# A change to a kernel

A Trainium2 kernel in raw Bass. Each change is traced through the code before it is run; then its result is given, and at the end why.

## The inputs

From the reference program:

~~~python
D_MODEL = 1024
BATCH = 1
SEQ = 2048
DEPTH = 1
MIX_WIDTH = D_MODEL
HGRN_WIDTH = D_MODEL // 2
HGRN_EXPAND = 128
HGRN_HEADS = HGRN_WIDTH // HGRN_EXPAND
HGRN_DV = HGRN_WIDTH // HGRN_HEADS
HGRN_CHUNK = 64
FOX_WIDTH = MIX_WIDTH - HGRN_WIDTH
FOX_HEAD_DIM = 64
FOX_HEADS = FOX_WIDTH // FOX_HEAD_DIM
Q_BLOCK = 128
D_FF = 4 * D_MODEL
NORM_EPS = 1e-6
SPLIT_SIZES = (HGRN_WIDTH, HGRN_WIDTH, HGRN_WIDTH, HGRN_WIDTH,
               FOX_WIDTH, FOX_WIDTH, FOX_WIDTH, FOX_HEADS)
IN_COLS = sum(SPLIT_SIZES)
SPLIT_POINTS = tuple(int(v) for v in np.cumsum(SPLIT_SIZES)[:-1])
kernel_name = "hymba_hgrn2_fox_hybrid"
_drawn_inputs = setup_inputs
def setup_inputs(seed: int = 0) -> dict:
    key = jax.random.key(seed)
    ks = jax.random.split(key, 12)
    f32 = jnp.float32
    x = jax.random.normal(ks[0], (BATCH, SEQ, D_MODEL), f32)
    lower_bounds = 0.1 * jax.random.normal(ks[1], (DEPTH, HGRN_WIDTH), f32)
    norm1_w = 1.0 + 0.02 * jax.random.normal(ks[2], (DEPTH, D_MODEL), f32)
    w_in = jax.random.normal(ks[3], (DEPTH, D_MODEL, IN_COLS), f32) * D_MODEL ** -0.5
    fox_f_bias = jax.random.uniform(ks[4], (DEPTH, FOX_HEADS), f32, minval=0.0, maxval=3.0)
    q_norm_w = 1.0 + 0.02 * jax.random.normal(ks[5], (DEPTH, FOX_HEAD_DIM), f32)
    k_norm_w = 1.0 + 0.02 * jax.random.normal(ks[6], (DEPTH, FOX_HEAD_DIM), f32)
    hgrn_norm_w = 1.0 + 0.02 * jax.random.normal(ks[7], (DEPTH, HGRN_DV), f32)
    w_out = jax.random.normal(ks[8], (DEPTH, MIX_WIDTH, D_MODEL), f32) * MIX_WIDTH ** -0.5
    norm2_w = 1.0 + 0.02 * jax.random.normal(ks[9], (DEPTH, D_MODEL), f32)
    w_up = jax.random.normal(ks[10], (DEPTH, D_MODEL, D_FF), f32) * D_MODEL ** -0.5
    w_down = jax.random.normal(ks[11], (DEPTH, D_FF, D_MODEL), f32) * D_FF ** -0.5
    return {"x": x, "lower_bounds": lower_bounds, "norm1_w": norm1_w, "w_in": w_in,
            "fox_f_bias": fox_f_bias, "q_norm_w": q_norm_w, "k_norm_w": k_norm_w,
            "hgrn_norm_w": hgrn_norm_w, "w_out": w_out, "norm2_w": norm2_w,
            "w_up": w_up, "w_down": w_down}
def setup_inputs(seed=0):
    import zlib
    import numpy as np
    out = dict(_drawn_inputs(seed))
    spreads = {}
    factors = {'q_norm_w': 8.0, 'k_norm_w': 8.0, 'hgrn_norm_w': 6.681, 'norm2_w': 3.372}
    for name, (base, spread) in spreads.items():
        noise = np.random.default_rng([zlib.crc32(name.encode()), seed]).standard_normal(out[name].shape)
        drawn = base * np.exp(spread * noise) if base else spread * noise
        out[name] = __import__('jax').numpy.asarray(drawn.astype(out[name].dtype))
    for name, factor in factors.items():
        out[name] = (out[name] * factor).astype(out[name].dtype)
    return out
~~~

## The kernel

This version passes the check below. Parts that the changes do not touch are left out, as marked.

~~~python
from contextlib import ExitStack
import concourse.bass as bass
from concourse import mybir
F32 = mybir.dt.float32
F32R = mybir.dt.float32r
ALU = mybir.AluOpType
ACT = mybir.ActivationFunctionType
AX = mybir.AxisListType
P = 128
BANK = 512
S = 2048
DM = 1024
DT = DM // P
TT = S // P
HH = 4
# ... lines 16 to 19 left out
NT = 5
# ... lines 21 to 28 left out
def wait_alone(eng, sem, value, passed):
    eng.wait_ge(sem, value)
    eng.sem_inc(passed, 1)
# ... lines 32 to 38 left out
def constants(nc, ctx, inp):
    def sb(name, shape, dt=F32):
        return ctx.enter_context(nc.sbuf_tensor(name, shape, dt))
    c = {
        "ident": sb("ident", [P, P]),
# ... lines 44 to 47 left out
        "lb": sb("lb", [P, HH]),
        "one_minus_lb": sb("one_minus_lb", [P, HH]),
# ... lines 50 to 57 left out
    lb_work = sb("lb_work", [P, 3, HH])
    with nc.Block() as block:
# ... lines 60 to 68 left out
        def _(pool):
# ... lines 70 to 73 left out
            nc.gpsimd.memset(c["ident"][:], 0.0).then_inc(pool_step, 1)
            pool.wait_ge(pool_step, 1)
            nc.gpsimd.affine_select(out=c["ident"][:], in_=c["ident"][:], compare_op=ALU.not_equal, fill=1.0,
# ... lines 77 to 79 left out
        def _(dve):
# ... lines 81 to 92 left out
            nc.vector.tensor_scalar(c["one_minus_lb"][:], c["lb"][:], -1.0, 1.0, ALU.mult, ALU.add).then_inc(lb_step, 1)
            dve.wait_ge(lb_step, 5)
        @block.scalar
        def _(act):
            act.wait_ge(lb_step, 1)
            nc.scalar.activation(lb_work[:, 1, :], lb_work[:, 0, :], ACT.Exp).then_inc(act_step, 1)
# ... lines 99 to 102 left out
def project(nc, ctx, c, inp, tok_out, ch_out):
# ... lines 104 to 109 left out
    def sem(name):
        return ctx.enter_context(nc.semaphore("p_" + name))
    x_in = [sem(f"x_in{k}") for k in range(2)]
    raw_in = [sem(f"raw_in{k}") for k in range(NRAW)]
    stored = [sem(f"stored{k}") for k in range(4)]
    first_in = [sem(f"first_in{k}") for k in range(DT // 2)]
    w1_in, ff_in, squared, rstd_step, scaled, tp_ready = (sem(n) for n in ("w1_in", "ff_in", "squared", "rstd_step", "scaled", "tp_ready"))
    ht_hi_done, ht_lo_done, w_hi_done, w_lo_done, w_used = (sem(n) for n in ("ht_hi", "ht_lo", "w_hi", "w_lo", "w_used"))
    ffw_hi_done, ffw_lo_done, w1_scaled = sem("ffw_hi"), sem("ffw_lo"), sem("w1_scaled")
    acc_ready, banks_free, act_out, summed, qk_rstd, dve_step = (
        sem(n) for n in ("acc_ready", "banks_free", "act_out", "summed", "qk_rstd", "dve_step"))
    with ExitStack() as own:
        def sb(name, shape, dt=F32):
            return own.enter_context(nc.sbuf_tensor("p_" + name, shape, dt))
# ... lines 124 to 135 left out
        acc = own.enter_context(nc.psum_tensor("p_acc", [P, 4, BANK], F32))
# ... lines 137 to 150 left out
        def piece_beside(ch, i, j):
            return [8 * (ch + 1) + 4 * (i - 2) + j] if isinstance(i, int) and ch + 1 < CH else []
        @block.sync
        def _(sp):
# ... lines 155 to 171 left out
            for ch in range(CH):
                def body(i, j, last):
# ... lines 174 to 180 left out
                    if ch < NT:
                        dst = tok_out[ch, 4 * i + j]
                    else:
                        dst = ch_out[ch - NT, i, :, j * BANK:(j + 1) * BANK]
                    sp.dma_start(dst, stage[:, j, :]).then_inc(stored[j], 16)
# ... lines 186 to 192 left out
        def _(pool):
            steps = [0]
            def tile_rstd(t, slot):
                pool.wait_ge(squared, 2 * t + 2)
                nc.gpsimd.tensor_tensor(rstd[:, slot:slot + 1], ss[:, slot, 0:1], ss[:, slot, 1:2],
                                        ALU.add).then_inc(rstd_step, 1)
                pool.wait_ge(rstd_step, 3 * t + 1)
                nc.gpsimd.tensor_tensor(rstd[:, slot:slot + 1], rstd[:, slot:slot + 1], c["eps_dm"][:],
                                        ALU.add).then_inc(rstd_step, 1)
# ... lines 202 to 214 left out
            for ch in range(CH):
                def body(i, j, last):
                    if ch == 0 and not (last and j >= 2):
                        tile_rstd(4 * i + j + 2, j % 2)
                    if ch in (FQ_, FK_):
                        n = 16 * (ch - 1) + 4 * i + j
                        pool.wait_ge(summed, n + 1)
                        nc.gpsimd.tensor_tensor(qrs[:, j % 2, :], qss[:, j % 2, :], c["eps_fd"][:],
                                                ALU.add).then_inc(qk_rstd, 1)
# ... lines 224 to 230 left out
        def _(act):
# ... lines 232 to 237 left out
            def tile_hi(t, slot):
                act.wait_ge(tp_ready, t + 1)
                nc.scalar.copy(ht_hi[:, :, bass.ds(t * P, P)], tpv[:, slot]).then_inc(ht_hi_done, 1)
            def cut_hi(m):
# ... lines 242 to 251 left out
                nc.scalar.copy(w_hi[:, m % NW, :], raw_piece(m)).then_inc(w_hi_done, 1)
# ... lines 253 to 262 left out
            nc.scalar.copy(ff_hi[:], ff_raw[:]).then_inc(ffw_hi_done, 1)
# ... lines 264 to 281 left out
        def _(dve):
# ... lines 283 to 293 left out
            dve.sem_inc(banks_free, 4)
# ... lines 295 to 304 left out
            for ch in range(CH):
                def body(i, j, last):
# ... lines 307 to 313 left out
                    src, dst = acc[:, j, :], stage[:, j, :]
                    if ch in (FQ_, FK_):
                        k = n - 16 * FQ_
                        dve.wait_ge(act_out, k + 1)
                        nc.vector.tensor_reduce(qss[:, j % 2, :], work[:].rearrange("p (h e) -> p h e", h=FH),
                                                AX.X, ALU.add).then_inc(summed, 1)
                    dve.wait_ge(stored[j], 16 * (4 * ch + i))
                    if ch in (V_, FV_):
                        if ch == FV_:
                            nc.vector.tensor_copy(c["ff_logit"][:, 4 * i + j, :], tp[:, j, 0:FH])
                        nc.vector.tensor_copy(dst, src).then_inc(banks_free, 1)
                    elif ch in (FQ_, FK_):
                        heads = dst.rearrange("p (h e) -> p h e", h=FH)
                        nc.vector.tensor_tensor(heads, src.rearrange("p (h e) -> p h e", h=FH),
# ... lines 328 to 333 left out
                    elif ch == G_:
                        k = n - 32
                        dve.wait_ge(act_out, 32 + n - 16 * G_ + 1)
                        nc.vector.tensor_tensor(dst, src, work[:], ALU.mult).then_inc(dve_step, 1)
                        dve.wait_ge(dve_step, 32 + n - 16 * G_ + 1)
                        nc.vector.tensor_tensor(dst.rearrange("p (h e) -> p h e", h=HH),
                                                dst.rearrange("p (h e) -> p h e", h=HH),
                                                c["hgrn_w"][:].unsqueeze(1).broadcast_to([P, HH, P]),
                                                ALU.mult).then_inc(banks_free, 1)
                    elif ch == NT:
                        nc.vector.tensor_scalar(dst, src, float(P) ** -0.5, None, ALU.mult).then_inc(banks_free, 1)
                    else:
                        dve.wait_ge(act_out, 48 + n - 16 * (CH - 1) + 1)
                        nc.vector.tensor_scalar(dst, work[:], c["one_minus_lb"][:, bass.ds(i, 1)],
                                                c["lb"][:, bass.ds(i, 1)], ALU.mult, ALU.add).then_inc(banks_free, 1)
                each_group(dve, body)
        @block.tensor
        def _(pe):
            def transpose_tile(t, slot):
                pe.wait_ge(scaled, t + 1)
                for d in range(DT):
                    last = nc.tensor.transpose(tpv[:, slot, d, :], xt[:, slot, d * P:(d + 1) * P], c["ident"][:])
                last.then_inc(tp_ready, 1)
            transpose_tile(0, 0)
            def token_major(ch, first):
                for t in range(TT):
# ... lines 360 to 366 left out
                    if isinstance(ch, int) and ch == FV_:
# ... lines 368 to 390 left out
                            m = three_pass(nc, acc[:, g, :], w_hi[:, s, col], w_lo[:, s, col], ht_hi[:, d, tok],
                                           ht_lo[:, d, tok], d == 0, d == DT - 1)
                        m.then_inc(acc_ready, 1)
            token_major(0, True)
            with pe.Fori(1, FV_) as ch:
                token_major(ch, False)
            token_major(FV_, False)
            token_major(G_, False)
            channel_major(NT)
            channel_major(NT + 1)
LV = 7
UN = BANK // P
def recurrence(nc, ctx, c, tok_in, ch_in, mix_out):
    def sem(name):
# ... lines 405 to 414 stand in the diff
            return own.enter_context(nc.sbuf_tensor("r_" + name, shape, dt))
        def ps(name, shape):
            return own.enter_context(nc.psum_tensor("r_" + name, shape, F32))
        q, f = sb("q", [P, 4, BANK]), sb("f", [P, 4, BANK])
# ... lines 419 to 425 stand in the diff
        keep = sb("keep", [P, BANK])
        mask = sb("mask", [P, LV + 1, P])
        pm = sb("pm", [P, 2, LV + 1, P])
        kdt = sb("kdt", [P, 2, P])
        state = sb("state", [P, 2, P])
        junk, oss, ors = sb("junk", [P, 2, P]), sb("oss", [P, 2]), sb("ors", [P, 2])
        mix = sb("mix", [P, 2, UN, P])
        a_ps = [ps(f"a{n}", [P, LV + 1, P]) for n in range(2)]
        kdt_ps, kdv_ps = ps("kdt_ps", [P, BANK]), ps("kdv_ps", [P, BANK])
        o_ps = [ps(f"o{n}", [P, BANK]) for n in range(2)]
        block = own.enter_context(nc.Block())
        def halves(ap, lvl):
            w = 64 >> lvl
            return ap.rearrange("p (n two w) -> p n two w", two=2, w=w)
        def each_head(eng, prologue, unit, epilogue):
# ... lines 441 to 453 stand in the diff
                sp.dma_start(q[:, u, :], ch_in[0, h, :, u * BANK:(u + 1) * BANK]).then_inc(q_in[u], 16)
                sp.dma_start(f[:, u, :], ch_in[1, h, :, u * BANK:(u + 1) * BANK]).then_inc(f_in[u], 16)
                for dst, group, done in ((v, V_, v_in), (g, G_, g_in)):
                    src = tok_in[group, u * UN:(u + 1) * UN, :, bass.ds(h * P, P)].rearrange("t p e -> p t e")
                    sp.dma_start(dst[:, u], src).then_inc(done[u], 16)
# ... lines 459 to 469 stand in the diff
                sp.wait_ge(stored[n], 16 * 2 * HH)
# ... lines 471 to 477 stand in the diff
                for lvl in range(1, LV):
                    w2 = 128 >> lvl
                    m = mask[:, lvl, :].rearrange("p (n w) -> p n w", w=w2)
                    nc.gpsimd.affine_select(out=m, in_=m, compare_op=ALU.is_ge, fill=0.0, base=0,
                                            pattern=[[-w2, P // w2], [0, w2]], channel_multiplier=1).then_inc(mask_step, 1)
                    step += 1
                    pool.wait_ge(mask_step, step)
                    nc.gpsimd.affine_select(out=m, in_=m, compare_op=ALU.is_ge, fill=0.0, base=w2 - 1,
                                            pattern=[[w2, P // w2], [0, w2]], channel_multiplier=-1).then_inc(mask_step, 1)
                    step += 1
                nc.gpsimd.tensor_copy(mask[:, LV, :], c["ident"][:]).then_inc(mask_step, 1)
# ... lines 489 to 502 stand in the diff
                    nc.gpsimd.tensor_tensor(k[:, u % 2, :], ones[:], f[:, u, :], ALU.subtract).then_inc(k_done, 1)
                    pool.wait_ge(k_done, n + 1)
                for lvl in ((), (0, 1, 2), (3, 4, 5), (6, 7))[part]:
                    pool.wait_ge(e_done, 8 * n + lvl + 1)
# ... lines 507 to 524 stand in the diff
                pool.wait_ge(osq_done, n + 1)
                pool.wait_ge(fin, n - 1 if i >= 2 else 16 * h)
# ... lines 527 to 540 stand in the diff
            def prepare(h, u, part):
                n = 4 * h + u
# ... lines 543 to 581 stand in the diff
            def prepare(h, u, part):
                n = 4 * h + u
                if part == 0:
                    dve.wait_ge(lnf_done, n + 1)
# ... lines 586 to 610 stand in the diff
                    nc.vector.tensor_tensor(dst, src, by, ALU.mult).then_inc(ql_done, 1)
            def mask_levels(h, i):
                n = 16 * h + i
                dve.wait_ge(a_ready, n + 1)
                if i >= 2:
                    dve.wait_ge(o_ready, n - 1)
                nc.vector.tensor_tensor(pm[:, i % 2], a_ps[i % 2][:], mask[:], ALU.mult).then_inc(pm_done, 1)
            def step_state(h, i):
                n = 16 * h + i
                dve.wait_ge(kdv_ready, n + 1)
                new = state[:, (i + 1) % 2, :]
                if i == 0:
                    nc.vector.tensor_copy(new, kdv_ps[:, 0:P]).then_inc(s_done, 1)
                else:
                    dve.wait_ge(s_done, n)
                    at = (i % 4) * P + P - 1
                    nc.vector.scalar_tensor_tensor(new, state[:, i % 2, :], eb[:, i // 4 % 2, at:at + 1], kdv_ps[:, 0:P],
                                                   ALU.mult, ALU.add).then_inc(s_done, 1)
            def finish(h, i):
                n = 16 * h + i
                u, ch = i // 4, i % 4
                dve.wait_ge(orstd, 2 * n + 2)
                if ch == 0:
                    dve.wait_ge(g_in[u], 16 * (h + 1))
# ... lines 635 to 658 stand in the diff
                finish(h, 15)
            each_head(dve, prologue, unit, epilogue)
        @block.tensor
        def _(pe):
            def level_products(h, i):
                n, u = 16 * h + i, i // 4
# ... lines 665 to 695 stand in the diff
                    pe.wait_ge(s_done, n)
# ... lines 697 to 703 stand in the diff
FAR = 2.0 ** 100
class Head:
    def __init__(self, n, slot, half):
        self.n, self.slot, self.half = n, slot, half
    def next(self):
        return Head(self.n + 1, 1 - self.slot, self.half + self.slot)
    def last(self):
        return Head(self.n - 1, 1 - self.slot, self.half - 1 + self.slot)
def tile_parts(i):
    n = (i + 1) * P
    if i == KB - 1:
        return [BANK] * 2 + [BANK // 2] * 4
    return [min(BANK, n - at) for at in range(0, n, BANK)]
S_RING, T_RING, LAG = 3, 4, 3
# ... lines 718 to 722 left out
def head_order(first=False, last=False, tail=False):
# ... lines 724 to 726 left out
    for g in range(1 if tail else QG):
        tg = (g - 1) % QG
        blocks = [] if first and g == 0 else blocks_of(tg)
        before = [(1, tg - 1, kb) for kb in range(4 * tg)] if g == 0 else blocks_of((g - 2) % QG)
# ... lines 731 to 734 left out
        for k, block in enumerate(blocks):
# ... lines 736 to 738 left out
            if k == LAG - 1 and before:
                work[-1].append(("copy",) + before[-1][:2])
            if k == LAG and before:
                work[-1].append(("fold",) + before[-1][:2])
        if tail:
            work += [[("product",) + block] for block in due[-LAG:]] + [[("copy",) + due[-1][:2], ("fold",) + due[-1][:2]]]
# ... lines 745 to 748 left out
        order.append(("step", g))
        done, delayed = 0, []
        scores = [(i, part) for i in range(4 * g, 4 * g + 4) for part in range(len(tile_parts(i)))]
        for k, (i, part) in enumerate(scores):
# ... lines 753 to 766 left out
def attention(nc, ctx, c, inp, tok_in, cum_dram, mix_out):
    def sem(name):
        return ctx.enter_context(nc.semaphore("a_" + name))
    names = ("bias_in", "gate_dve", "gate_act", "gate_pe", "gate_pool", "cum_stored", "consts_done", "q_in", "k_in", "v_in",
             "s_ready", "scored", "p_ready", "t_ready", "t_hi", "t_lo", "u_out", "hi_done", "k_cut", "q_cut", "v_cut",
             "pv_done", "o_copied", "fin", "recip_done")
    (bias_in, gate_dve, gate_act, gate_pe, gate_pool, cum_stored, consts_done, q_in, k_in, v_in, s_ready, scored, p_ready,
     t_ready, t_hi, t_lo, u_out, hi_done, k_cut, q_cut, v_cut, pv_done, o_copied, fin, recip_done) = (sem(n) for n in names)
    passed_dve, passed_pool, passed_sp = sem("passed_dve"), sem("passed_pool"), sem("passed_sp")
    cb_in = [sem(f"cb_in{n}") for n in range(2)]
    stored = [sem(f"stored{n}") for n in range(2)]
    with ExitStack() as own:
        def sb(name, shape, dt=F32):
            return own.enter_context(nc.sbuf_tensor("a_" + name, shape, dt))
# ... lines 781 to 799 left out
        o_ps = ps("o", [P, BANK])
        own_block = own.enter_context(ExitStack())
        def load(sp, h):
            for dst, group, done in ((kraw, FK_, k_in), (qraw, FQ_, q_in), (vraw, FV_, v_in)):
                sp.dma_start(dst[:], tok_in[group, :, :, bass.ds(h.n * FD, FD)].rearrange("t p e -> p t e")).then_inc(done, 16)
# ... lines 805 to 826 left out
        def unit_out(act, h, u, slot, ring):
            act.wait_ge(t_ready, ring + 1)
            nc.scalar.copy(unit_places(h, u)[1], t_ps[slot][:]).then_inc(u_out, 1)
        def unit_in(pe, h, u, slot):
# ... lines 831 to 835 left out
            for k, t in enumerate(tiles):
# ... lines 837 to 840 left out
        with nc.Block() as block:
# ... lines 842 to 864 left out
            def _(act):
# ... lines 866 to 868 left out
                nc.scalar.activation(gy[:], gy[:], ACT.Exp, scale=-1.0).then_inc(gate_act, 1)
# ... lines 870 to 876 left out
            def _(dve):
                xv = gx[:].rearrange("p (t h) -> p t h", h=FH)
                dve.wait_ge(bias_in, 16)
                nc.vector.tensor_tensor(xv, c["ff_logit"][:], bias[:].unsqueeze(1).broadcast_to([P, TT, FH]),
                                        ALU.add).then_inc(gate_dve, 1)
                nc.vector.tensor_copy(ident_r[:], c["ident"][:]).then_inc(consts_done, 1)
                nc.vector.tensor_tensor(fold[:], c["ident"][:, 0:FD], c["ident"][:, FD:P], ALU.add)
# ... lines 884 to 896 left out
                nc.vector.tensor_tensor_scan(gy[:], gz[:], s_ps[0][:, 0:P], 0.0, ALU.mult, ALU.add).then_inc(gate_dve, 1)
# ... lines 898 to 901 left out
                nc.vector.tensor_scalar(gz[:], gy[:], gx[:, 0:1], None, ALU.add).then_inc(gate_dve, 2)
                dve.wait_ge(gate_dve, 8)
            @block.tensor
            def _(pe):
                pe.wait_ge(gate_dve, 3)
                nc.tensor.transpose(s_ps[0][:, 0:P], gx[:], c["ident"][:]).then_inc(gate_pe, 1)
# ... lines 908 to 931 left out
        def each_head(eng, run):
            h = first_head
            run(h, FIRST, At(h, FIRST, None))
            with eng.Fori(0, (FH - 2) // 2) as m:
                for h in (Head(2 * m + 1, 1, m), Head(2 * m + 2, 0, m + 1)):
                    run(h, MIDDLE, At(h, MIDDLE, MIDDLE))
            h = Head(FH - 1, 1, FH // 2 - 1)
            run(h, LAST, At(h, LAST, MIDDLE))
            h = Head(FH, 0, FH // 2)
            run(h, TAIL, At(h, TAIL, LAST))
# ... lines 942 to 948 left out
        def _(sp):
# ... lines 950 to 952 left out
            def run(h, order, at):
# ... lines 954 to 959 left out
                if order is not FIRST:
                    b = h.last()
                    wait_alone(sp, fin, QG * h.n, passed_sp)
# ... lines 963 to 965 left out
            each_head(sp, run)
# ... lines 967 to 969 left out
        def _(pool):
# ... lines 971 to 974 left out
            each_head(pool, run)
        @block.scalar
        def _(act):
            def run(h, order, at):
                ring = blocks = products = 0
                for item in order:
                    kind, slot = item[0], (at.slot + ring) % T_RING
                    if kind == "step" and order is not FIRST:
                        act.wait_ge(fin, QG * h.n + item[1] - QG + 1)
                    elif kind == "exp":
# ... lines 985 to 988 left out
                        nc.scalar.activation(row, row, ACT.Exp, scale=-1.0, bias=low[:, i, n:n + 1],
# ... lines 990 to 993 left out
                    elif kind == "block":
# ... lines 995 to 999 left out
                        nc.scalar.copy(pt_hi[:, blocks % 4, j0:], t_ps[slot][:, j0:]).then_inc(t_hi, 1)
# ... lines 1001 to 1003 left out
                    elif kind == "copy":
                        act.wait_ge(pv_done, at.product + products)
                        act.wait_ge(t_ready, at.ring + ring)
                        nc.scalar.copy(ot[:], o_ps[:]).then_inc(o_copied, 1)
                    elif kind == "fold":
                        ring += 1
            each_head(act, run)
        @block.vector
        def _(dve):
            def run(h, order, at):
                ring = blocks = folds = s = 0
                for item in order:
                    kind, slot = item[0], (at.slot + ring) % T_RING
                    if kind == "step":
# ... lines 1018 to 1020 left out
                    elif kind == "score":
# ... lines 1022 to 1028 left out
                        nc.vector.tensor_tensor_reduce(out=p[:, i // 4 % 2, i % 4, at0:at0 + w], in0=s_ps[s % S_RING][:, 0:w],
                                                       in1=cb[:, h.slot, at0:at0 + w], scale=1.0, scalar=start,
                                                       op0=ALU.add, op1=ALU.min,
# ... lines 1032 to 1042 left out
                    elif kind == "fold":
# ... lines 1044 to 1051 left out
                        nc.vector.tensor_tensor(stage[:, o.slot, 4 * g:4 * g + 4, :],
                                                t_ps[slot][:, 0:4 * FD].rearrange("p (j e) -> p j e", e=FD),
                                                recip[:, g, :].unsqueeze(2).broadcast_to([P, 4, FD]), ALU.mult).then_inc(fin, 1)
                        ring, folds = ring + 1, folds + 1
            each_head(dve, run)
        @block.tensor
        def _(pe):
            bank_read = {"block": t_lo, "prep": u_out, "fold": fin}
# ... lines 1060 to 1090 left out
                            m = nc.tensor.transpose(t_ps[slot][:, j * P:(j + 1) * P], p[:, g % 2, j, kb * P:(kb + 1) * P], c["ident"][:])
# ... lines 1092 to 1117 left out
FT = BANK // P
CW = DM // BANK
def mix_and_mlp(nc, ctx, c, inp, mix_in, out):
# ... lines 1121 to 1125 left out
    def sem(name):
        return ctx.enter_context(nc.semaphore("m_" + name))
# ... lines 1128 to 1130 left out
    (w2_in, out_stored, w_hi_done, w_lo_done, mix_t, mt_hi_done, mt_lo_done, o_ready, added, squared, rstd_step, scaled,
     h_t, ht_hi_done, ht_lo_done, up_ready, relu_done, sq_done, u_hi_done, u_lo_done, down_ready, w2_scaled, out_hi_done,
     out_lo_done) = (sem(n) for n in names)
    out_in = [sem(f"out_in{k}") for k in range(4)]
    mix_in_done = [sem(f"mix_in{k}") for k in range(2)]
    raw_in = [sem(f"raw_in{k}") for k in range(NRAW)]
    x_in = [sem(f"x_in{k}") for k in range(HT)]
    with ExitStack() as own:
        def sb(name, shape, dt=F32):
            return own.enter_context(nc.sbuf_tensor("m_" + name, shape, dt))
# ... lines 1141 to 1148 left out
        w2 = sb("w2", [P, DM])
# ... lines 1150 to 1175 left out
        def _(sp):
            def load_piece(m, src, r):
                if not (isinstance(m, int) and m < NRAW):
                    sp.wait_ge(w_lo_done, m - NRAW + 1)
                sp.dma_start(raw[:, r, :], src).then_inc(raw_in[r], 16)
# ... lines 1181 to 1193 left out
            sp.dma_start(w2[:], bcast(inp["norm2_w"], DM)).then_inc(w2_in, 16)
            load_w_out(2)
            load_w_out(3)
            for half in range(2):
# ... lines 1198 to 1206 left out
                def chunk(f, last):
                    for k in range(8):
                        src = w_down[:, bass.ds(f * FT + k // 2, 1), k % 2 * BANK:(k % 2 + 1) * BANK]
# ... lines 1210 to 1226 left out
        def _(pool):
# ... lines 1228 to 1230 left out
            def tile_rstd(n):
                s = slice(n % 2, n % 2 + 1)
                pool.wait_ge(squared, 2 * n + 2)
                nc.gpsimd.tensor_tensor(rstd[:, s], ss[:, n % 2, 0:1], ss[:, n % 2, 1:2], ALU.add).then_inc(rstd_step, 1)
                pool.wait_ge(rstd_step, 3 * n + 1)
                nc.gpsimd.tensor_tensor(rstd[:, s], rstd[:, s], c["eps_dm"][:], ALU.add).then_inc(rstd_step, 1)
                pool.wait_ge(rstd_step, 3 * n + 2)
                nc.gpsimd.tensor_tensor(rstd[:, s], rstd[:, s], c["neg_half"][:, 0:1], ALU.pow).then_inc(rstd_step, 1)
            for half in range(2):
# ... lines 1240 to 1246 left out
                def chunk(f, last):
# ... lines 1248 to 1255 left out
        def _(act):
            def cut_hi(s, r, uses):
                act.wait_ge(raw_in[r], 16 * uses)
                nc.scalar.copy(w_hi[:, s, :], raw[:, r, :]).then_inc(w_hi_done, 1)
            def cut_out_hi(half, m):
                act.wait_ge(out_in[m // 4], 16 * (half + 1))
                nc.scalar.copy(w_hi[:, m, :], raw_out(m)).then_inc(out_hi_done, 1)
# ... lines 1263 to 1271 left out
            def mix_hi(half, t):
                n = HT * half + t
                act.wait_ge(mix_t, n + 1)
                if t >= 2:
                    act.wait_ge(o_ready, 2 * (n - 2) + 2)
                nc.scalar.copy(mt_hi[:, t % 2], mtp).then_inc(mt_hi_done, 1)
            def norm_hi(half, t):
                act.wait_ge(h_t, HT * half + t + 1)
                nc.scalar.copy(ht_hi[:, :, t * P:(t + 1) * P], htp).then_inc(ht_hi_done, 1)
            for half in range(2):
# ... lines 1282 to 1289 left out
                for t in range(HT):
                    if 1 <= t < HT - 1:
                        mix_hi(half, t + 1)
                    if t == HT - 1:
                        act.wait_ge(o_ready, 2 * HT * (half + 1) - 1)
# ... lines 1295 to 1302 left out
                act.wait_ge(o_ready, 2 * HT * (half + 1))
                def chunk(f, last):
                    for k in range(8):
# ... lines 1306 to 1316 left out
                        nc.scalar.copy(u_hi[:, k % 4, k // 4 * BANK:(k // 4 + 1) * BANK], relu[:, k % 2, :]).then_inc(u_hi_done, 1)
# ... lines 1318 to 1326 left out
        def _(dve):
# ... lines 1328 to 1337 left out
            def add(t, k, bank):
                cols = acc[:, t, k * BANK:(k + 1) * BANK]
                nc.vector.tensor_tensor(cols, cols, bank, ALU.add).then_inc(added, 1)
# ... lines 1341 to 1346 left out
            for half in range(2):
# ... lines 1348 to 1352 left out
                if half == 0:
                    dve.wait_ge(w2_in, 16)
                    nc.vector.tensor_scalar(w2[:], w2[:], float(DM) ** 0.5, None, ALU.mult).then_inc(w2_scaled, 1)
# ... lines 1356 to 1368 left out
                def chunk(f, last):
# ... lines 1370 to 1384 left out
        def _(pe):
            def turn(src, dst):
                for d in range(DT):
                    m = nc.tensor.transpose(dst[:, d, :], src[:, d * P:(d + 1) * P], c["ident"][:])
                return m
# ... lines 1390 to 1399 left out
            for half in range(2):
# ... lines 1401 to 1419 left out
                def chunk(f, last):
# ... lines 1421 to 1481 left out
~~~

## The check

Each version is built for the chip and then run in the instruction-level simulator with its race detector on. The run must end, and the outputs must be finite and agree with the reference within bounds. A version can fail by a data race, a semaphore race, a deadlock, NaN or inf, wrong values, a read of memory that it has not written, or a refusal by the build. The simulator fills memory that was never written with NaN and refuses most reads of bytes that still belong to an earlier tile. The race detector takes semaphore waits and drains, with what follows from them, as order. Queue order serves between TensorE's matmuls and transposes, except in the row-tile case below; on another engine it does not order a compute instruction's write after an earlier compute instruction's read, whatever the distance. It also counts as data races, when nothing orders them, two engines on one PSUM bank and 32-partition quadrant, reads included; two matmuls from different row tiles of one tiling mode into one bank and quadrant; and two Pool instructions in which different Q7 cores both read or both write the same 16 partitions, the cores being counted from each operand's start partition. A wait on an engine's compute instruction covers its earlier compute instructions. Most reads of SBUF or PSUM bytes last written under another tensor's name are refused, padding included.

## Change 1, to the kernel above

~~~diff
--- before.py
+++ after.py
@@ -405,10 +405,10 @@
         return ctx.enter_context(nc.semaphore("r_" + name))
     q_in, f_in, v_in, g_in = ([sem(f"{n}_in{k}") for k in range(4)] for n in "qfvg")
     stored = [sem(f"stored{k}") for k in range(2)]
-    (zeroed, mask_step, masks_done, k_done, lnf_done, b_done, eb_done, d_done, e_done, ql_done, kl_done, a_ready, pm_done,
-     asum_step, kdt_ready, kdt_done, kdv_ready, s_done, o_ready, osq_done, orstd, fin) = (sem(n) for n in (
-         "zeroed", "mask_step", "masks_done", "k_done", "lnf_done", "b_done", "eb_done", "d_done", "e_done", "ql_done",
-         "kl_done", "a_ready", "pm_done", "asum_step", "kdt_ready", "kdt_done", "kdv_ready", "s_done", "o_ready",
+    (zeroed, blank_done, mask_step, masks_done, k_done, lnf_done, b_done, eb_done, d_done, e_done, ql_done, kl_done, a_ready, pm_done,
+     kdt_ready, kdt_done, kdv_ready, s_done, o_ready, osq_done, orstd, fin) = (sem(n) for n in (
+         "zeroed", "blank_done", "mask_step", "masks_done", "k_done", "lnf_done", "b_done", "eb_done", "d_done", "e_done", "ql_done",
+         "kl_done", "a_ready", "pm_done", "kdt_ready", "kdt_done", "kdv_ready", "s_done", "o_ready",
          "osq_done", "orstd", "fin"))
     with ExitStack() as own:
         def sb(name, shape, dt=F32):
@@ -419,7 +419,7 @@
         v, g = sb("v", [P, 4, UN, P]), sb("g", [P, 4, UN, P])
         lnf, b = sb("lnf", [P, BANK]), sb("b", [P, BANK])
         eb, k = sb("eb", [P, 2, BANK]), sb("k", [P, 2, BANK])
-        e = sb("e", [P, LV + 1, BANK])
+        e = sb("e", [P, 2, LV + 1, BANK])
         ql, kl = sb("ql", [P, 2, LV, BANK]), sb("kl", [P, 2, LV, BANK])
         qb, kd = sb("qb", [P, 2, BANK]), sb("kd", [P, 2, BANK])
         ones = sb("ones", [P, BANK])
@@ -441,13 +441,25 @@
             prologue()
             with eng.Fori(0, HH - 1) as h:
                 for u in range(4):
-                    unit(h, u, True)
+                    unit(h, u)
                 epilogue(h)
             for u in range(4):
-                unit(HH - 1, u, u < 3)
+                unit(HH - 1, u)
             epilogue(HH - 1)
         def nxt(h, u, by=1):
             return h + (u + by) // 4, (u + by) % 4
+        def next_chunk(h, i):
+            if isinstance(h, int) and i == 15:
+                return None
+            return h + (i + 1) // 16, (i + 1) % 16
+        def first_parts(prepare):
+            for part in range(4):
+                prepare(0, 0, part)
+            prepare(0, 1, 0)
+        def prepare_beside(prepare, h, u, chunk):
+            by = 1 if chunk < 3 else 2
+            if not (isinstance(h, int) and u + by > 3):
+                prepare(*nxt(h, u, by), (chunk + 1) % 4)
         @block.sync
         def _(sp):
             def load(h, u):
@@ -459,11 +471,11 @@
             def prologue():
                 for u in range(3):
                     load(0, u)
-            def unit(h, u, more):
+            def unit(h, u):
                 sp.wait_ge(fin, 16 * h + 4 * u + 4)
                 dst = mix_out[u * UN:(u + 1) * UN, :, bass.ds(h * P, P)].rearrange("t p e -> p t e")
                 sp.dma_start(dst, mix[:, u % 2]).then_inc(stored[u % 2], 16)
-                if more and not (isinstance(h, int) and u > 0):
+                if not (isinstance(h, int) and u > 0):
                     load(*nxt(h, u, 3))
             each_head(sp, prologue, unit, lambda h: None)
             for n in range(2):
@@ -471,7 +483,11 @@
         @block.gpsimd
         def _(pool):
             def prologue():
-                nc.gpsimd.memset(kl[:], 0.0).then_inc(zeroed, 1)
+                pool.sem_inc(kl_done, 8)
+                nc.gpsimd.memset(kl[:, 0], 0.0).then_inc(zeroed, 1)
+                pool.wait_ge(zeroed, 1)
+                for part in range(4):
+                    prepare(0, 0, part)
                 nc.gpsimd.memset(mask[:], 1.0).then_inc(mask_step, 1)
                 pool.wait_ge(mask_step, 1)
                 step = 1
@@ -489,14 +505,13 @@
                 step += 1
                 pool.wait_ge(mask_step, step)
                 pool.sem_inc(masks_done, 1)
-                pool.wait_ge(zeroed, 1)
-                for part in range(4):
-                    prepare(0, 0, part)
+                nc.gpsimd.memset(kl[:, 1], 0.0).then_inc(zeroed, 1)
+                pool.wait_ge(zeroed, 2)
             def prepare(h, u, part):
                 n = 4 * h + u
-                if part == 0:
+                if part == 1:
                     if isinstance(n, int) and n == 0:
-                        pool.wait_ge(zeroed, 4)
+                        pool.wait_ge(blank_done, 1)
                     pool.wait_ge(f_in[u], 16 * (h + 1))
                     if not (isinstance(n, int) and n < 2):
                         pool.wait_ge(a_ready, 4 * n - 4)
@@ -507,18 +522,10 @@
                     if lvl < LV:
                         dst = halves(kl[:, u % 2, lvl, :], lvl)[:, :, 0, :]
                         src = halves(k[:, u % 2, :], lvl)[:, :, 0, :]
-                        by = halves(e[:, lvl, :], lvl)[:, :, 0, :]
+                        by = halves(e[:, u % 2, lvl, :], lvl)[:, :, 0, :]
                     else:
-                        dst, src, by = kd[:, u % 2, :], k[:, u % 2, :], e[:, LV, :]
+                        dst, src, by = kd[:, u % 2, :], k[:, u % 2, :], e[:, u % 2, LV, :]
                     nc.gpsimd.tensor_tensor(dst, src, by, ALU.mult).then_inc(kl_done, 1)
-            def add_levels(h, i):
-                n = 16 * h + i
-                pool.wait_ge(pm_done, n + 1)
-                for step, half in enumerate((4, 2, 1)):
-                    if step:
-                        pool.wait_ge(asum_step, 3 * n + step)
-                    nc.gpsimd.tensor_tensor(pm[:, i % 2, 0:half, :], pm[:, i % 2, 0:half, :],
-                                            pm[:, i % 2, half:2 * half, :], ALU.add).then_inc(asum_step, 1)
             def out_rstd(h, i):
                 n = 16 * h + i
                 s = slice(i % 2, i % 2 + 1)
@@ -527,14 +534,12 @@
                 nc.gpsimd.tensor_tensor(ors[:, s], oss[:, s], c["eps_p"][:], ALU.add).then_inc(orstd, 1)
                 pool.wait_ge(orstd, 2 * n + 1)
                 nc.gpsimd.tensor_tensor(ors[:, s], ors[:, s], c["neg_half"][:, 0:1], ALU.pow).then_inc(orstd, 1)
-            def unit(h, u, more):
+            def unit(h, u):
                 for part in range(4):
                     i = 4 * u + part
-                    add_levels(h, i)
                     if i >= 1:
                         out_rstd(h, i - 1)
-                    if more:
-                        prepare(*nxt(h, u), part)
+                    prepare_beside(prepare, h, u, part)
             each_head(pool, prologue, unit, lambda h: out_rstd(h, 15))
         @block.scalar
         def _(act):
@@ -543,39 +548,42 @@
                 if part == 0:
                     act.wait_ge(f_in[u], 16 * (h + 1))
                     nc.scalar.activation(lnf[:], f[:, u, :], ACT.Ln).then_inc(lnf_done, 1)
+                if part == 1:
                     act.wait_ge(b_done, n + 1)
                     if not (isinstance(n, int) and n < 2):
                         act.wait_ge(s_done, 4 * n - 4)
                     nc.scalar.activation(eb[:, u % 2, :], b[:], ACT.Exp).then_inc(eb_done, 1)
-                for lvl in ((0, 1, 2), (3, 4, 5, 6, 7), (), ())[part]:
+                for lvl in ((0, 1, 2), (3, 4, 5), (6, 7), ())[part]:
                     act.wait_ge(d_done, 8 * n + lvl + 1)
                     if lvl < LV:
-                        ev = halves(e[:, lvl, :], lvl)
+                        ev = halves(e[:, u % 2, lvl, :], lvl)
                         nc.scalar.activation(ev[:, :, 1, :], ev[:, :, 1, :], ACT.Exp)
                         nc.scalar.activation(ev[:, :, 0, :], ev[:, :, 0, :], ACT.Exp, scale=-1.0).then_inc(e_done, 1)
                     else:
-                        nc.scalar.activation(e[:, LV, :], e[:, LV, :], ACT.Exp, scale=-1.0).then_inc(e_done, 1)
+                        nc.scalar.activation(e[:, u % 2, LV, :], e[:, u % 2, LV, :], ACT.Exp, scale=-1.0).then_inc(e_done, 1)
+            def turned(h, i):
+                n = 16 * h + i
+                act.wait_ge(kdt_ready, n + 1)
+                if not (isinstance(n, int) and n < 2):
+                    act.wait_ge(kdv_ready, n - 1)
+                nc.scalar.copy(kdt[:, i % 2, :], kdt_ps[:, 0:P]).then_inc(kdt_done, 1)
             def square_out(h, i):
                 n = 16 * h + i
                 act.wait_ge(o_ready, n + 1)
                 act.wait_ge(orstd, 2 * (n - 1) if i >= 2 else 32 * h)
                 nc.scalar.activation(junk[:, i % 2, :], o_ps[i % 2][:, 0:P], ACT.Square,
                                      accum_out=oss[:, i % 2:i % 2 + 1]).then_inc(osq_done, 1)
-            def unit(h, u, more):
+            def unit(h, u):
                 for part in range(4):
                     i = 4 * u + part
-                    n = 16 * h + i
-                    act.wait_ge(kdt_ready, n + 1)
-                    if i >= 2:
-                        act.wait_ge(kdv_ready, n - 1)
-                    nc.scalar.copy(kdt[:, i % 2, :], kdt_ps[:, 0:P]).then_inc(kdt_done, 1)
+                    if next_chunk(h, i):
+                        turned(*next_chunk(h, i))
                     if i >= 1:
                         square_out(h, i - 1)
-                    if more:
-                        prepare(*nxt(h, u), part)
+                    prepare_beside(prepare, h, u, part)
             def prologue():
-                for part in range(4):
-                    prepare(0, 0, part)
+                first_parts(prepare)
+                turned(0, 0)
             each_head(act, prologue, unit, lambda h: square_out(h, 15))
         @block.vector
         def _(dve):
@@ -586,25 +594,25 @@
                     dve.wait_ge(eb_done, n)
                     nc.vector.tensor_tensor_scan(b[:], keep[:], lnf[:], 0.0, ALU.mult, ALU.add).then_inc(b_done, 1)
                     dve.wait_ge(b_done, n + 1)
-                for lvl in ((0, 1, 2), (3, 4, 5, 6, 7), (), ())[part]:
-                    if not (isinstance(n, int) and n < 1):
+                for lvl in ((0, 1, 2), (3, 4, 5), (6, 7), ())[part]:
+                    if not (isinstance(n, int) and n < 2):
                         dve.wait_ge(kl_done, 8 * n + lvl - 7)
                     w2 = 128 >> lvl if lvl < LV else P
                     bv = b[:].rearrange("p (n w) -> p n w", w=w2)
                     at = w2 // 2 - 1 if lvl < LV else P - 1
-                    nc.vector.tensor_tensor(e[:, lvl, :].rearrange("p (n w) -> p n w", w=w2), bv,
+                    nc.vector.tensor_tensor(e[:, u % 2, lvl, :].rearrange("p (n w) -> p n w", w=w2), bv,
                                             bv[:, :, at:at + 1].broadcast_to([P, BANK // w2, w2]),
                                             ALU.subtract).then_inc(d_done, 1)
                 for lvl in ((), (0, 1), (2, 3, 4), (5, 6, 7))[part]:
-                    if lvl == 0 and not (isinstance(n, int) and n < 2):
-                        dve.wait_ge(o_ready, 4 * n - 4)
+                    if lvl in (0, LV) and not (isinstance(n, int) and n < 2):
+                        dve.wait_ge(o_ready if lvl else a_ready, 4 * n - 4)
                     if lvl < LV:
                         dve.wait_ge(e_done, 8 * n + lvl + 1)
                         if lvl == 0:
                             dve.wait_ge(q_in[u], 16 * (h + 1))
                         dst = halves(ql[:, u % 2, lvl, :], lvl)[:, :, 1, :]
                         src = halves(q[:, u, :], lvl)[:, :, 1, :]
-                        by = halves(e[:, lvl, :], lvl)[:, :, 1, :]
+                        by = halves(e[:, u % 2, lvl, :], lvl)[:, :, 1, :]
                     else:
                         dve.wait_ge(eb_done, n + 1)
                         dst, src, by = qb[:, u % 2, :], q[:, u, :], eb[:, u % 2, :]
@@ -635,24 +643,28 @@
                     dve.wait_ge(stored[u % 2], 16 * (2 * h + u // 2))
                 nc.vector.scalar_tensor_tensor(mix[:, u % 2, ch, :], o_ps[i % 2][:, 0:P], ors[:, i % 2:i % 2 + 1],
                                                g[:, u, ch, :], ALU.mult, ALU.mult).then_inc(fin, 1)
-            def unit(h, u, more):
+            def unit(h, u):
                 for part in range(4):
                     i = 4 * u + part
                     mask_levels(h, i)
                     step_state(h, i)
                     if i >= 2:
                         finish(h, i - 2)
-                    if more:
-                        prepare(*nxt(h, u), part)
+                    prepare_beside(prepare, h, u, part)
             def prologue():
-                nc.vector.memset(ones[:], 1.0).then_inc(zeroed, 1)
-                nc.vector.memset(ql[:], 0.0).then_inc(zeroed, 1)
-                nc.vector.memset(keep[:], 1.0).then_inc(zeroed, 1)
-                dve.wait_ge(zeroed, 4)
-                nc.vector.memset(keep[:].rearrange("p (n w) -> p n w", w=P)[:, :, 0:1], 0.0).then_inc(zeroed, 1)
-                dve.wait_ge(zeroed, 5)
-                for part in range(4):
+                nc.vector.memset(ones[:], 1.0).then_inc(blank_done, 1)
+                nc.vector.memset(keep[:], 1.0).then_inc(blank_done, 1)
+                dve.wait_ge(blank_done, 2)
+                nc.vector.memset(keep[:].rearrange("p (n w) -> p n w", w=P)[:, :, 0:1], 0.0).then_inc(blank_done, 1)
+                dve.wait_ge(blank_done, 3)
+                prepare(0, 0, 0)
+                nc.vector.memset(ql[:, 0], 0.0).then_inc(blank_done, 1)
+                dve.wait_ge(blank_done, 4)
+                for part in range(1, 4):
                     prepare(0, 0, part)
+                nc.vector.memset(ql[:, 1], 0.0).then_inc(blank_done, 1)
+                prepare(0, 1, 0)
+                dve.wait_ge(blank_done, 5)
                 dve.wait_ge(masks_done, 1)
             def epilogue(h):
                 finish(h, 14)
@@ -665,31 +677,41 @@
                 t = slice(i % 4 * P, i % 4 * P + P)
                 if i % 4 == 0:
                     pe.wait_ge(ql_done, 8 * (4 * h + u) + 8)
-                    pe.wait_ge(kl_done, 8 * (4 * h + u) + 8)
+                    pe.wait_ge(kl_done, 8 * (4 * h + u) + 16)
                 if i >= 2:
                     pe.wait_ge(pm_done, n - 1)
                 for lvl in range(LV):
                     nc.tensor.matmul(a_ps[i % 2][:, lvl, :], kl[:, u % 2, lvl, t], ql[:, u % 2, lvl, t], start=True, stop=True)
                 nc.tensor.matmul(a_ps[i % 2][:, LV, :], k[:, u % 2, t], q[:, u, t], start=True, stop=True).then_inc(a_ready, 1)
+            def turn(h, i):
+                n, u = 16 * h + i, i // 4
+                if i % 4 == 0:
+                    pe.wait_ge(kl_done, 8 * (4 * h + u) + 16)
+                if not (isinstance(n, int) and n < 1):
+                    pe.wait_ge(kdt_done, n)
+                nc.tensor.transpose(kdt_ps[:, 0:P], kd[:, u % 2, i % 4 * P:(i % 4 + 1) * P],
+                                    c["ident"][:]).then_inc(kdt_ready, 1)
             def output(h, i):
                 n, u, ch = 16 * h + i, i // 4, i % 4
                 t = slice(ch * P, ch * P + P)
                 if ch == 0:
                     pe.wait_ge(v_in[u], 16 * (h + 1))
-                pe.wait_ge(asum_step, 3 * n + 3)
+                pe.wait_ge(pm_done, n + 1)
                 pe.wait_ge(fin, n - 1 if i >= 2 else 16 * h)
-                m = nc.tensor.matmul(o_ps[i % 2][:, 0:P], pm[:, i % 2, 0, :], v[:, u, ch, :], start=True, stop=i == 0)
+                for lvl in range(LV + 1):
+                    m = nc.tensor.matmul(o_ps[i % 2][:, 0:P], pm[:, i % 2, lvl, :], v[:, u, ch, :], start=lvl == 0,
+                                         stop=i == 0 and lvl == LV)
                 if i > 0:
                     pe.wait_ge(s_done, n)
                     m = nc.tensor.matmul(o_ps[i % 2][:, 0:P], qb[:, u % 2, t], state[:, i % 2, :], start=False, stop=True)
                 m.then_inc(o_ready, 1)
-            def unit(h, u, more):
+            def unit(h, u):
                 for part in range(4):
                     i = 4 * u + part
                     n = 16 * h + i
                     level_products(h, i)
-                    pe.wait_ge(kdt_done, n)
-                    nc.tensor.transpose(kdt_ps[:, 0:P], kd[:, u % 2, part * P:(part + 1) * P], c["ident"][:]).then_inc(kdt_ready, 1)
+                    if next_chunk(h, i):
+                        turn(*next_chunk(h, i))
                     if i >= 1:
                         output(h, i - 1)
                     pe.wait_ge(kdt_done, n + 1)
@@ -697,7 +719,7 @@
                     if part == 0:
                         pe.wait_ge(v_in[u], 16 * (h + 1))
                     nc.tensor.matmul(kdv_ps[:, 0:P], kdt[:, i % 2, :], v[:, u, part, :], start=True, stop=True).then_inc(kdv_ready, 1)
-            each_head(pe, lambda: None, unit, lambda h: output(h, 15))
+            each_head(pe, lambda: turn(0, 0), unit, lambda h: output(h, 15))
 KB = S // P
 QG = KB // 4
 SW = 2 * BANK
~~~

### Trace

1. Hunks, with n = 4h+u for units and c = 16h+i for chunks.
- Semaphores: `blank_done` added, `asum_step` removed.
- `e` becomes [P, 2, 8, 512], slot u%2.
- `each_head` drops `more`; `prepare_beside` runs parts 1, 2, 3 of unit n+1 at chunks 0 to 2 and part 0 of unit n+2 at chunk 3.
- SP: load guard loses `more`.
- Pool: `sem_inc(kl_done, 8)`, `kl` zeroed by slot, `k` written in part 1, `add_levels` removed.
- ACT: `eb` moved to part 1, levels regrouped, `turned` one chunk ahead.
- DVE: levels regrouped, `ql` level 0 waits on `a_ready`, `qb` on `o_ready`, memsets counted on `blank_done`.
- PE: `kl_done` waits +16, `turn` one chunk ahead, `output` sums eight `pm` levels in `o_ps`.

2. SBUF space, KiB per partition: q, f, v, g 32; lnf, b 4; eb, k 8; e 32 (was 16); ql, kl 56; qb, kd 8; ones, keep 4; mask 4; pm 8; kdt, state, junk 3; mix 4. Total 163, plus constants whose shapes are left out. By the skill's figure of about 208, 45 KiB remain. PSUM is unchanged: 2+2+1+1+1+1 = 8 banks.

3. SP: at the last head, the old and new guards both load only at u = 0. Same loads.

4. `kl_done` offset. After level l of unit m the count is 8+8m+l+1. DVE waits `8 * n + lvl - 7` before writing `e[:, u % 2, lvl]`; this equals 8+8(n-2)+lvl+1, Pool's read of the same slot and level in unit n-2. n = 2, lvl 0: 9, met by unit 0 level 0. PE waits 8n+16, all eight levels of unit n. Final count 8+128 = 136; the largest PE wait is 8·15+16 = 136. The sequencer increment comes first on Pool, before any engine increment and in the same stream, so the values are unambiguous.

5. Other users of `e`. ACT's in-place Exp of unit n-2 precedes Pool's read through `e_done`, so step 4 covers it. DVE's own `ql` read of `e` in unit n-2: is it complete before DVE overwrites? For n = 2, level 0 was read in prepare(0,1) and is written in prepare(2,0), which first runs `dve.wait_ge(b_done, n + 1)` on a later DVE scan. Levels 5, 6 of n-2 are read in prepare(n-2,3), which precedes prepare(n,0) as well. The `b_done` wait covers all of them.

6. `b`. The scan of unit n runs at chunk 3 of unit n-2. Readers of the old `b`: ACT's `eb`, covered by `dve.wait_ge(eb_done, n)`, issued at chunk 0 of unit n-2 on ACT; and DVE's own subtractions of unit n-1, levels 0 to 2 in part 0, levels 3 to 5 in part 1 and levels 6, 7 in part 2. Is the scan ordered after DVE's reads at levels 6, 7? Queue order does not serve. Among the waits between them:
- prepare(n-1,3) waits `e_done` 8(n-1)+6 and +7 for levels 5, 6; ACT raised these after `d_done` waits for levels 5, 6. Level 6 is covered.
- Level 7 in that part waits only `o_ready` 4(n-1)-4 and `eb_done`, not `e_done` for level 7.
- The scan waits `lnf_done` n+1. ACT issues that Ln in prepare(n,0), after prepare(n-1,2), where `act.wait_ge(d_done, 8 * n + lvl + 1)` ran for level 7. The Ln follows that wait on ACT, so its increment carries the order. For n = 1, `first_parts` has the same sequence. Closed by that `d_done` wait.

7. `lnf`. ACT writes `lnf` for unit n in part 0; the last reader is the scan of n-1. ACT's prepare(n-1,1) ran `act.wait_ge(b_done, n + 1)` with its own n, earlier in the stream. Ordered, including the write-after-write.

8. `eb[:, u % 2]`, written in part 1 of unit n at chunk 0 of unit n-1. `s_done` 4n-4 covers `step_state` of unit n-2's last chunk, and with it the earlier `qb` read. DVE reaches that step at chunk 3 of n-2 needing `kdv_ready`, which needs `turned` of that chunk, issued by ACT one chunk earlier. No cycle arises.

9. Pool. `k` of unit n is written in part 1 after `a_ready` 4n-4, the last products of n-2; those also free `kl[:, u % 2]`. `kd` of n-2 is last read by turn(4n-5), issued after level_products(4n-6) and before level_products(4n-5), so `a_ready` 4n-4 covers it. The `k_done` count is still one per unit. `ones` is ordered by `blank_done` 1. `kl[:, 1]` is zeroed and waited (`zeroed` 2) before unit 1. `zeroed` now has only Pool increments, `blank_done` only DVE increments, 5 in all.

10. DVE prologue. `keep` is waited at 2 and 3; `ql[:, 0]` at 4 before part 1; `ql[:, 1]` at 5 before prepare(1,1). prepare(1,0) needs `eb_done` 1 and `lnf_done` 2; ACT's chain there needs only `d_done` up to 8, given in part 2. PE reads the zero halves through `ql_done`, `kl_done`. All written before read.

11. `ql`, `qb`. `ql` of n-2 is read only by level products, covered by `a_ready` 4n-4. `qb` of n-2 is last read by output(4n-5), giving `o_ready` 4n-4. DVE waits for it at chunk 2 of unit n-1; PE issues that output at chunk 4n-4, needing `pm_done` 4n-4, `fin` 4n-6 and `s_done` 4n-5, all from earlier DVE chunks. At a head boundary it is the epilogue output(h,15), with `fin` 16h+14 from finish(h,13) at chunk 15.

12. `kdt_ps` and `kdt`. turn(c) waits `kdt_done` c, the copy of c-1; turned(c) waits `kdt_ready` c+1; PE and ACT alternate on the bank. `kdt[:, i % 2]` is reused after `kdv_ready` c-1. In the loop at i = 15, `next_chunk` gives (h+1, 0); for the int last head it gives None. Total 64 turns. At chunk 3 of unit n-1, turn(4n) needs `kl_done` 8n+16, from Pool's prepare(n,3) at chunk 2. Pool there first needs `osq_done` for chunk 4n-3, from output(4n-3), issued by PE at chunk 4n-2, and `e_done` level 7 from ACT's chunk 1. Both lie earlier.

13. Removed `add_levels`. `output` waits `pm_done` c+1 directly. `pm[:, i % 2]` is rewritten after `o_ready` c-1 for i ≥ 2; for i = 0, 1 DVE's epilogue finish(h,15) waited `orstd`, which follows `o_ready` of the last output. The group has `start=lvl == 0` once and `stop` on the last matmul; the kdv matmul targets another bank. The sum over levels of pmᵀ·v is the old product by linearity. Operands are SBUF fp32 [128,128], the output 128 columns in one bank. `a_ps` reuse at i = 0 is covered since output(h,15) waited `pm_done` 16h+16.

14. Guards at the last head: u = 2, chunk 3 gives 4 > 3, skipped; u = 1, chunk 3 prepares unit 15 part 0; u = 3 prepares nothing. In the loop, h = 2, u = 3 prepares (3,1) part 0. `f` for unit n+2 is loaded after `fin` of unit n-1, which DVE finishes at chunk 1 of unit n, before ACT needs it at chunk 3. The reload of `f[:, u]` follows `fin` of that unit, after its Ln and `k`.

15. No fault follows from the printed lines. The riskiest new access is the scan into `b` after DVE's level-7 read, closed by ACT's `d_done` wait ahead of the Ln that raises `lnf_done`. A pass is expected.

Verdict before the run: it passes the check (chance of passing: 77 in 100).

### Result

The version passed the check.

## Why change 1 passed

A near version failed with a data race:

~~~text
PsumBankConflict: PSUM bank conflict (core 0): Activation READ(r_kdt_ps) and the earlier PE WRITE(r_kdt_ps) both use PSUM bank 4, partitions 0-31, and nothing orders them: the earlier instruction is PE instruction #3210 and engine Activation is only synchronized with PE instructions through #3201.
Prior Instruction I-7887 :  PE Matmult wait:S[r_kdt_done]>=R[PE_tmp_7884] out=[dt.float32@r_kdt_ps_set+128:[[512, 128], [1, 128]]] in=[dt.float32@ident_set:[[128, 128], [1, 128]], dt.float32@r_kd_set+128:[[1024, 128], [1, 128]]] start_tensor_calc=True stop_tensor_calc=True is_transpose=True tile_size=(128, 128) tile_position=(0, 0)  update:S[r_kdt_ready]++1
[cut]
~~~

From that version to this one:

~~~diff
--- before.py
+++ after.py
@@ -567,5 +567,5 @@
                 if not (isinstance(n, int) and n < 2):
                     act.wait_ge(kdv_ready, n - 1)
-                nc.scalar.copy(kdt[:, i % 2, :], kdt_ps[:, i % 2 * P:(i % 2 + 1) * P]).then_inc(kdt_done, 1)
+                nc.scalar.copy(kdt[:, i % 2, :], kdt_ps[:, 0:P]).then_inc(kdt_done, 1)
             def square_out(h, i):
                 n = 16 * h + i
@@ -688,7 +688,7 @@
                 if i % 4 == 0:
                     pe.wait_ge(kl_done, 8 * (4 * h + u) + 16)
-                if not (isinstance(n, int) and n < 2):
-                    pe.wait_ge(kdt_done, n - 1)
-                nc.tensor.transpose(kdt_ps[:, i % 2 * P:(i % 2 + 1) * P], kd[:, u % 2, i % 4 * P:(i % 4 + 1) * P],
+                if not (isinstance(n, int) and n < 1):
+                    pe.wait_ge(kdt_done, n)
+                nc.tensor.transpose(kdt_ps[:, 0:P], kd[:, u % 2, i % 4 * P:(i % 4 + 1) * P],
                                     c["ident"][:]).then_inc(kdt_ready, 1)
             def output(h, i):
~~~

The tightest place is `kdt_ps`, one [128, 512] fp32 tensor, a single 2 KiB PSUM bank, which PE writes in `turn` and ACT reads in `turned`, now one chunk ahead. The check counts two engines on one bank and quadrant as a race whatever the columns, and the Trainium skill, PSUM — Partial Sum Buffer, states that a different address in the same bank and quadrant still collides on the chip.

This version makes the two alternate. The transpose of chunk n runs after `pe.wait_ge(kdt_done, n)`, the copy of chunk n-1, and the copy runs after `act.wait_ge(kdt_ready, n + 1)`.

The near version split the bank into two 128-column halves by `i % 2` and waited only `kdt_done, n - 1`, the copy of chunk n-2. The transpose of chunk n could then overlap ACT's copy of chunk n-1. The message shows this: I-7887 writes `r_kdt_ps_set+128`, an odd chunk, in bank 4, partitions 0-31, and ACT is synchronized with PE only through #3201 against #3210. The gap of 9 fits eight level matmuls plus one transpose, so the pair is likely `turn(0, 1)` against `turned(0, 0)`. The simulator pass settles nothing about the chip (not run).

The trace in hindsight. Step 12 decided it: `turn` waits `kdt_done` c and `turned` waits `kdt_ready` c+1, so PE and ACT alternate on the bank, the order the near version lacked. Step 2 rested on left-out shapes of the constants; the accepted build settles the space doubt. Step 15 ranked the scan into `b` as the riskiest access; the near run points to `kdt_ps`, and the pass shows the detector accepts the chain through ACT's `d_done` wait from step 6.

To carry over. When a PE write into PSUM is moved ahead of another engine's read, check that the write waits for the latest read of the same bank, since two column halves of one bank do not act as two buffers.
